# A change to a kernel

A Trainium2 kernel in Tile. Each change is traced through the code before it is run; then its result is given, and at the end why.

## The inputs

From the reference program:

~~~python
D_MODEL = 1024
BATCH = 1
SEQ = 256
DEPTH = 2
HEAD_DIM = 64
N_HEADS_DIFF = 4
N_HEADS_FOX = 4
N_HEADS_SB = 4
N_HEADS_DSA = 4
N_IDX_HEADS = 8
IDX_DIM = 64
TOPK_MAX = 256
ROPE_THETA = 500000.0
ROPE_DIM = HEAD_DIM // 4
Q_BLOCK = 128
D_FF = 2816
N_BRANCH = 4
NORM_EPS = 1e-6
SUBLN_EPS = 1e-5
W_DIFF = N_HEADS_DIFF * 2 * HEAD_DIM
W_FOX = N_HEADS_FOX * HEAD_DIM
W_SB = N_HEADS_SB * HEAD_DIM
W_DSA = N_HEADS_DSA * HEAD_DIM
IN_SPLITS = (
    W_DIFF, W_DIFF, W_DIFF,
    W_FOX, W_FOX, W_FOX, N_HEADS_FOX,
    W_SB, W_SB, W_SB,
    W_DSA, W_DSA, W_DSA, N_IDX_HEADS * IDX_DIM, IDX_DIM, N_IDX_HEADS,
)
IN_WIDTH = sum(IN_SPLITS)
DEPTH_2 = 1
CTX_LEN = 256
GRID_W = 64
H_A = 4
DK_A = 128
DV_A = 128
C_A = H_A * DV_A
SHORT_CONV = 5
CHUNK = 64
H_B = 8
N_B = 64
C_B = H_B * N_B
LORA_W = 64
LORA_A = 64
LORA_G = 128
A_COLS = 4 * C_A + 4 * H_A
B_COLS = 3 * C_B + 2 * LORA_W + 2 * LORA_A + LORA_G
IN_COLS = A_COLS + B_COLS + 2 * D_MODEL
N_GROUPS = 4
TOP_K = 2
def setup_inputs(seed=0):
    out = dict(first_inputs(seed))
    for name, value in second_inputs(seed + 1).items():
        if name != "x":
            out[name + "_2"] = value
    return out
def setup_inputs(seed=0):
    import zlib
    import numpy as np
    out = dict(_drawn_inputs(seed))
    spreads = {}
    factors = {'ffn1_norm': 3.379,
     'mix_norm': 2.924,
     'lam_q2': 7.79,
     'lam_k2': 3.192,
     'diff_gain': 5.582,
     'b_gate': 8.0,
     'ffn2_norm': 4.225,
     'ada_b_2': 5.162,
     'norm_mix_g_2': 3.646,
     'gdn_a_log_2': 3.123,
     'gdn_onorm_g_2': 7.61,
     'rwkv_w2_2': 6.528,
     'rwkv_a0_2': 8.0,
     'rwkv_k_k_2': 35.024,
     'rwkv_k_a_2': 4.048,
     'rwkv_lnx_g_2': 64.0,
     'rwkv_lnx_b_2': 64.0,
     'router_grp_b_2': 200.0,
     'router_exp_b_2': 56.832,
     'c_ctx_2': 4.399,
     'norm_ffn_g_2': 8.0,
     'router_grp_2': 4.484,
     'router_exp_2': 4.494,
     'moe_w_gate_2': 4.345,
     'moe_w_up_2': 4.003,
     'moe_w_down_2': 4.021}
    for name, (base, spread) in spreads.items():
        noise = np.random.default_rng([zlib.crc32(name.encode()), seed]).standard_normal(out[name].shape)
        drawn = base * np.exp(spread * noise) if base else spread * noise
        out[name] = __import__('jax').numpy.asarray(drawn.astype(out[name].dtype))
    for name, factor in factors.items():
        out[name] = (out[name] * factor).astype(out[name].dtype)
    return out
~~~

## The kernel

This version passes the check below. Parts that the changes do not touch are left out, as marked.

~~~python
import math
from contextlib import ExitStack, contextmanager, nullcontext
import concourse.bass as bass
import concourse.tile as tile
from concourse import mybir
F32 = mybir.dt.float32
F32R = mybir.dt.float32r
I32 = mybir.dt.int32
AF = mybir.ActivationFunctionType
OP = mybir.AluOpType
AX = mybir.AxisListType
PSUM = bass.MemoryType.PSUM
P = 128
T = 256
# ... lines 15 to 17 left out
class Weights:
    def __init__(self, pool, raw, nraw, part, npart, parts=None):
        self.pool, self.raw, self.nraw, self.part, self.npart = pool, raw, nraw, part, npart
        self.parts = parts or pool
# ... lines 22 to 25 left out
        self.ctx = ctx
        self.const = ctx.enter_context(tc.tile_pool(name="const", bufs=1))
        self.psum = ctx.enter_context(tc.tile_pool(name="ps", bufs=1, space=PSUM))
# ... lines 29 to 31 left out
        self.W = None
# ... lines 33 to 35 left out
        self.ident = c.tile([P, P], F32, name="ident")
        nc.gpsimd.affine_select(self.ident, self.ones, pattern=[[1, P]], base=0, channel_multiplier=-1,
                                compare_op=OP.is_equal, fill=0.0)
        self.mhalf = c.tile([P, 1], F32, name="mhalf")
        nc.vector.memset(self.mhalf, -0.5)
    def pool(self, name, side="left", bufs=1):
        return self.tc.tile_pool(name=name, bufs=bufs, side=side, reuse_waits="tile")
    @contextmanager
    def use(self, W=None, **banks):
        was = self.W, self.banks
        self.W, self.banks = W or self.W, dict(self.banks, **banks)
        yield
        self.W, self.banks = was
# ... lines 49 to 51 left out
    def ps(self, kind, shape, name):
        tag, bufs = self.banks[kind]
        return (self.psuma if tag in "aw" else self.psum).tile(shape, F32, tag=tag, name=name, bufs=bufs)
    def raw(self, src, shape, W=None):
        W = W or self.W
# ... lines 57 to 69 left out
        nc, W = self.nc, self.W
        shape = list(view.shape)
# ... lines 72 to 82 left out
        shape = list(ss.shape)
# ... lines 84 to 86 left out
        nc.gpsimd.tensor_tensor(r, v, self.mhalf.to_broadcast(shape), op=OP.pow)
# ... lines 88 to 91 left out
        self.nc.gpsimd.affine_select(m, m, pattern=[[step, P]], base=0, channel_multiplier=-step,
                                     compare_op=op, fill=fill)
# ... lines 94 to 97 left out
    def split(self, h, l, src, eng=None):
# ... lines 99 to 125 left out
    def rms(self, pool, x, t, eps, name="n", sq=None):
# ... lines 127 to 130 left out
    def norm_pair(self, pool, x, rs, A, B=None, keep=None, full=None):
        nc = self.nc
        keep = keep or self.np
# ... lines 134 to 167 left out
    def gates(self, pool, b, h, w_gate, bias, ths=None):
# ... lines 169 to 171 left out
                th = pool.tile([P, 4, T], F32, tag="th", name="th", bufs=3) if ths is None else ths[d // 4]
# ... lines 173 to 183 left out
    def branch(self, y, w_br, th, merged, first, ins=(), th_in=()):
# ... lines 185 to 230 left out
        self.k, self.items, self.at = k, [], {}
# ... lines 232 to 235 left out
        for name, _, n in self.items:
# ... lines 237 to 262 left out
class Block1:
# ... lines 264 to 278 left out
    def norm_T(self, *ahead):
        k = self.k
        with k.tc.tile_pool(name="nt", bufs=1, reuse_waits="tile") as p, k.use(s=k.banks["a"]):
# ... lines 282 to 292 left out
    def ffn(self, ahead_gain, w_gu, w_down, beside=None, after=None, tail=2, silu=False, wtp=None):
        k, nc = self.k, self.k.nc
        with k.tc.tile_pool(name="ffn", bufs=2, reuse_waits="tile") as fp:
# ... lines 296 to 392 left out
class Mixer(Block1):
    def setup(self):
# ... lines 395 to 398 left out
        with k.tc.tile_pool(name="mset", bufs=1, reuse_waits="tile") as p:
# ... lines 400 to 477 left out
    def proj_feat(self, h, w, start, nch, scale=None):
# ... lines 479 to 519 left out
    def logits(self, q, qo, kk, ko, b, t, fox=False, mask=None):
# ... lines 521 to 556 left out
        pt = k.ps("s", [P, 384], "ptp")
# ... lines 558 to 568 left out
        py = [k.ps("a", [P, 4, P], "py") for _ in range(2)]
# ... lines 570 to 611 left out
        py = k.ps("s", [P, T], "pyv")
# ... lines 613 to 620 left out
    def attn_soft(self, q, qo, kk, ko, v, voff, cq=None, masks=None):
# ... lines 622 to 651 left out
        pt = k.ps("s", [4, T], "ptc")
# ... lines 653 to 726 left out
    def mixer(self, l):
# ... lines 728 to 730 left out
        with k.tc.tile_pool(name="mix", bufs=1, reuse_waits="tile") as mp, ExitStack() as att:
# ... lines 732 to 779 left out
            with k.tc.tile_pool(name="wo", bufs=1, reuse_waits="tile") as wo, k.use(
# ... lines 781 to 789 left out
EMH = math.exp(-0.5)
class Block2:
    def __init__(self, k, a, rows, pool):
        self.k, self.a, self.R, self.cst = k, a, rows, pool
        tc, nc, ctx = k.tc, k.nc, k.ctx
# ... lines 795 to 799 left out
        for b in (0, 32):
            v = sel[b:b + 4].rearrange("p (a b) -> p a b", a=4)
            nc.gpsimd.affine_select(v, k.ones[b:b + 4].unsqueeze(1).to_broadcast([4, 4, P]),
                                    pattern=[[1, 4], [0, P]], base=0, channel_multiplier=-1,
                                    compare_op=OP.is_equal, fill=0.0)
            self.sel4.append(v)
        self.sel8 = sel[64:72].rearrange("p (a b) -> p a b", a=8)
        nc.gpsimd.affine_select(self.sel8, k.ones[64:72, 0:64].unsqueeze(1).to_broadcast([8, 8, 64]),
                                pattern=[[1, 8], [0, 64]], base=0, channel_multiplier=-1,
                                compare_op=OP.is_equal, fill=0.0)
        self.halves = c.tile([P, 2], F32, name="halves")
        nc.vector.memset(self.halves, 0.0)
        for q in range(4):
            nc.vector.memset(self.halves[32 * q:32 * q + 16, 0:1], 1.0)
        nc.vector.tensor_scalar(self.halves[:, 1:2], self.halves[:, 0:1], -1.0, 1.0, op0=OP.mult, op1=OP.add)
    def inverse(self, U, nb, size):
        k, nc = self.k, self.k.nc
# ... lines 817 to 829 stand in the diff
        nc.gpsimd.memset(Y.rearrange("p a b -> p (a b)")[:, 0:B * B:B + 1], 1.0)
        pr = pool.tile([P, B * B], F32, tag="inv", name="Pb", bufs=3)
        for i in range(B - 2, -1, -1):
            n = B - 1 - i
            prv = pr[:, :n * n].rearrange("p (j k) -> p j k", j=n)
            nc.vector.tensor_tensor(prv, W[:, i + 1:, i].unsqueeze(1).to_broadcast([P, n, n]),
                                    Y[:, i + 1:, i + 1:].rearrange("p k j -> p j k"), op=OP.mult)
            nc.vector.tensor_reduce(Y[:, i, i + 1:], prv, axis=AX.X, op=OP.add)
# ... lines 838 to 845 stand in the diff
        DT, DD = back
        st = [slice(32 * b, 32 * b + 32) for b in range(4)]
        diag = [slice(32 * b % size, 32 * b % size + 32) for b in range(4)]
        def bmm(tag, n, todo):
            ps = k.ps(tag, [P, B, n], "ps_inv")
            for j in range(B):
                for b, lhs, rhs in todo:
                    nc.tensor.matmul(ps[st[b], j], lhs[:, j], rhs[:, j], start=True, stop=True)
# ... lines 854 to 860 stand in the diff
        nc.vector.tensor_tensor(DD[:, :, 0:B], DD[:, :, 0:B], pd, op=OP.add)
# ... lines 862 to 880 stand in the diff
        Q = []
        for g in (slice(0, m), slice(m, B)):
            d = pool.tile([64, m, 64], F32, tag="t2", name="D", bufs=self.t2)
            nc.gpsimd.memset(d[st[0], :, 32:], 0.0)
            nc.vector.tensor_copy(d[st[0], :, 0:32], DD[st[0], g])
            nc.vector.tensor_copy(d[st[1], :, 32:], DD[st[1], g])
            nc.scalar.activation(d[st[1], :, 0:32], pd[st[1], g], AF.Copy)
            pq = k.ps("g", [P, m, 64], "ps_inv")
            for n in range(m):
                nc.tensor.matmul(pq[hi, n], U[lo, g.start + n, hi], d[:, n], start=True, stop=True)
            q = pool.tile([P, m, 64], F32, tag="t2", name="Q", bufs=self.t2)
            nc.vector.tensor_copy(q[hi], pq[hi])
            Q.append((g, q))
        for g, q in Q:
            px = k.ps("g", [P, m, 64], "ps_inv")
# ... lines 896 to 910 left out
        W = k.W
# ... lines 912 to 935 left out
            pad = pool.tile([P, 2, T + 4], F32, tag="t2", name="pad", bufs=self.t2)
# ... lines 937 to 957 left out
        ob = pool.tile([P, 4, T], F32, tag="l2b", name="l2b") if both else None
        for t, pt in self.tok_of(ft):
# ... lines 960 to 983 left out
    def gdn_proj(self, u, w, with_out):
        nc = self.k.nc
        cwr = self.R["gdn_conv_2"]
        cw = lambda base: (lambda tap, ch: cwr[:, tap * 12 + base + ch: tap * 12 + base + ch + 1])
        ab = self.keep.tile([16, 2, T], F32, name="ab")
        def ev_ab(i, m, pg):
            nc.scalar.activation(ab[:, 0], pg[:16, 0], AF.Copy)
            nc.vector.tensor_copy(ab[:, 1], rev(pg[:16, 0]))
        self.proj(u, w, 4 * A_C, 16, ev_ab)
        kc = self.conv(u, w, A_C, cw(4))
        vc = self.conv(u, w, 2 * A_C, cw(8))
        qc = self.conv(u, w, 0, cw(0)) if with_out else None
        return ab, qc, kc, vc
    def gdn(self, cols, s0, with_out, name, Sout=None):
        k, nc, pool = self.k, self.k.nc, self.pool
        ab, qT, kT, vc = cols
# ... lines 1000 to 1003 left out
        G = pool.tile([P, 2, 2, 4], F32, tag="G", name="G")
# ... lines 1005 to 1019 left out
        for dn in range(4):
# ... lines 1021 to 1027 left out
        for dn in range(4):
            nc.tensor.transpose(pcol[:, dn], gcT[:, dn], k.ident[:4, :4])
        col = pool.tile([P, 4, 4], F32, tag="col", name="col")
# ... lines 1031 to 1039 left out
        kds = pool.tile([P, 4, 4], F32, tag="kds", name="kds")
        nc.vector.tensor_tensor(kds, pgt, col, op=OP.subtract)
# ... lines 1042 to 1045 left out
            gr = pool.tile([4, 2, P], F32, tag="t2", name="gr", bufs=self.t2)
# ... lines 1047 to 1058 left out
        kd = pool.tile([P, 4, 4, P], F32, tag="kd", name="kd")
        for n in range(2):
            nc.gpsimd.tensor_tensor(kd[:, n], ktok[:, n], kds[:, n].unsqueeze(2).to_broadcast([P, 4, P]), op=OP.mult)
        for n, pt in self.tok_of(kTb):
            nc.vector.tensor_tensor(kd[:, 2 + n], pt, kds[:, 2 + n].unsqueeze(2).to_broadcast([P, 4, P]), op=OP.mult)
        if with_out:
            self.l2n(qT, 128.0 ** -0.5, [pool.tile([P, 4, P], F32, tag="t2", name="qtok", bufs=self.t2) for _ in range(2)],
                     False, True)
# ... lines 1067 to 1072 left out
        U = pool.tile([P, 4, 4, P], F32, tag="U", name="U")
        if with_out:
            qk = pool.tile([P, 4, 4, P], F32, tag="q8", name="qk")
        b4 = lambda ap: ap.unsqueeze(1).to_broadcast([P, 4, P])
        def factors(h):
            bb = k.ps("s", [P, 4, P], "bb")
            nc.tensor.matmul(bb, self.sel4[1][:, h], beT, start=True, stop=True)
            Eb = pool.tile([P, 4, P], F32, tag="t2", name="Eb", bufs=self.t2)
            nc.vector.tensor_tensor(Eb, bb, b4(self.nm_gt), op=OP.mult)
            gb = k.ps("s", [P, 4, P], "gb")
# ... lines 1083 to 1090 stand in the diff
            return h, E, Eb
        def products(h, E, Eb):
            pk = k.ps("g", [P, 4, P], "pk")
            for dn in range(4):
                kv = kTd[dn // 2][:, h, dn % 2 * P:dn % 2 * P + P]
                nc.tensor.matmul(pk[:, dn], kv, kv, start=True, stop=True)
            nc.vector.tensor_tensor(U[:, h], Eb, pk, op=OP.mult)
            if with_out:
                pq = k.ps("g", [P, 4, P], "pkq")
# ... lines 1100 to 1113 left out
        XT = self.inverse(U.rearrange("p a b c -> p (a b) c"), 16, P)
        XT = XT.rearrange("p (a b) c -> p a b c", a=4)
# ... lines 1116 to 1121 left out
                Sn = Sout if n == 1 else pool.tile([P, 4, 2, P], F32, tag="Sa", name="Sa")
# ... lines 1123 to 1127 left out
                    r = pool.tile([P, 4, P], F32, tag="t2", name="r", bufs=self.t2)
# ... lines 1129 to 1152 left out
        out = pool.tile([P, 2, 4, P], F32, tag="kd", name="go")
# ... lines 1154 to 1166 left out
            tmp = pool.tile([P, 4, P], F32, tag="t2", name="otm", bufs=self.t2)
# ... lines 1168 to 1173 left out
def revd(ap, dims):
    a = [list(z) for z in ap.ap]
    off = ap.offset
    for d in dims:
        s, n = a[d]
        off += s * (n - 1)
        a[d] = [-s, n]
    return bass.AP(tensor=ap.tensor, offset=off, ap=a)
class Rwkv(Block2):
    HB = 64
    MU = dict(r=0, k=4, v=8, w=12, a=13, g=14)
    def rwkv_setup(self):
        k, nc, a, R = self.k, self.k.nc, self.a, self.R
        c = self.cst
        self.ind = c.tile([P, 2], F32, name="ind")
        nc.vector.memset(self.ind, 0.0)
        for h in range(2):
            nc.vector.memset(self.ind[64 * h:64 * h + 64, h:h + 1], 1.0)
# ... lines 1192 to 1210 stand in the diff
        nc.vector.tensor_scalar(self.kah, R["rwkv_k_a_2"], 0.5, None, op0=OP.mult)
        nc.vector.tensor_scalar(self.kac, R["rwkv_k_a_2"], -0.5, 1.0, op0=OP.mult, op1=OP.add)
        self.W2 = c.tile([P, 512], F32, name="W2")
# ... lines 1214 to 1216 left out
    def shifted(self, u, w, start, nch, mu0, colmajor, out):
        k, nc, pool = self.k, self.k.nc, self.pool
        def evict(i, m, pg):
# ... lines 1220 to 1247 stand in the diff
        if with_out:
# ... lines 1249 to 1255 stand in the diff
            nc.vector.tensor_scalar(kk[:, p], kT[:, p], kkw[:, p:p + 1], None, op0=OP.mult)
            sq = pool.tile([P, T], F32, tag="cum", name="ksq", bufs=2)
            nc.gpsimd.tensor_tensor(sq, kk[:, p], kk[:, p], op=OP.mult)
            for t in range(2):
                nc.tensor.matmul(pss[:, t, 2 * p:2 * p + 2], sq[:, t * P:t * P + P], self.ind, start=True, stop=True)
        rk = k.rstd(pool, pss, 1.0, 1e-6, "kr")
# ... lines 1262 to 1268 stand in the diff
            nc.tensor.matmul(pb, self.sel8[:, 2 * p:2 * p + 2].rearrange("p a b -> p (a b)"), rkT, start=True, stop=True)
            nc.vector.tensor_tensor(kk[:, p], kk[:, p], pb, op=OP.mult)
        out = None
        for hf in range(2):
            SV = pool.tile([P, 2, 4, 4, 64], F32, tag="SV", name="SV")
            for d in range(2):
                vh = vT[:, 2 * hf:2 * hf + 2]
                if d == 1:
                    vr = pool.tile([P, 2, T], F32, tag="t2", name="vTb", bufs=self.t2)
                    nc.vector.tensor_copy(vr, rev(vh))
                    vh = vr
                for t in range(2):
                    pt = k.ps("s", [P, 2, P], "ptv")
                    for p in range(2):
                        nc.tensor.transpose(pt[:, p], vh[:, p, t * P:(t + 1) * P], k.ident)
# ... lines 1284 to 1310 stand in the diff
            p, pd = 2 * hf + pl, 2 * d + pl
            hs = slice(64 * d, 64 * d + 64)
            cs = slice(p * P, p * P + P)
            pw = k.ps("s", [P, 2, T], "pw")
            nc.tensor.matmul(pw[:, 0], self.W2[hs, cs], lo[hs, 0], start=True, stop=True)
            nc.tensor.matmul(pw[:, 1], self.A2[hs, cs], lo[hs, 1], start=True, stop=True)
            th = pool.tile([P, 2, T], F32, tag="t2", name="th", bufs=self.t2)
# ... lines 1318 to 1388 stand in the diff
                nc.tensor.matmul(pbon[:, t], q[:, t * P:t * P + P], self.ind, start=True, stop=True)
            nc.vector.tensor_copy(bon[:, :, 2 * pl:2 * pl + 2], pbon)
        last = None
        for pl in range(2):
            for d in range(2):
                BK = first(pl, d)
                if last is not None:
                    second(*last)
                last = pl, d, BK
            if with_out:
                bonus(pl)
# ... lines 1400 to 1406 stand in the diff
            yp = [k.ps("g", [P, 2, 2, 64], "yr") for _ in range(2)]
        def outputs(c, lhs, rhs, first, last):
            for d in range(2):
                cn = 3 - c if d else c
                for pl in range(2):
# ... lines 1412 to 1418 stand in the diff
            if S is not None:
                pa = k.ps("s", [P, 4, 64], "pa")
                for pd in range(4):
                    for b in (slice(0, 64), slice(64, P)):
# ... lines 1423 to 1438 stand in the diff
                for h in range(2):
                    b = slice(64 * h, 64 * h + 64)
                    nc.tensor.matmul(pS[b, pd], BKT[:, pd, c, b], SV[:, h, c, pd], start=True, stop=True)
# ... lines 1442 to 1448 stand in the diff
            else:
# ... lines 1450 to 1456 stand in the diff
        y = self.keep.tile([P, 2, 256], F32, tag="yrw", name="yrw")
        for h in range(2):
            nc.scalar.activation(y.rearrange("p t (a h b) -> p h t a b", h=2, b=64)[:, h], yp[h], AF.Copy)
        return lambda: self.rwkv_out(hf, y, gate, ob)
class Tail(Rwkv):
    NG, NE, FE = 4, 8, 256
# ... lines 1463 to 1472 left out
    def ada(self, pool, units, s, dst, keep=None, pace=(), after=()):
# ... lines 1474 to 1505 left out
        src = v[8 * i:8 * i + 8].rearrange("a b -> (a b)").unsqueeze(0).to_broadcast([P, D])
# ... lines 1507 to 1516 left out
    def gdn_out(self, o, oa):
        k, nc, pool = self.k, self.k.nc, self.pool
        ss = pool.tile([P, 2, 4], F32, tag="l2s", name="oss", bufs=2)
        for t in range(2):
            sq = pool.tile([P, 4, P], F32, tag="t2", name="osq", bufs=self.t2)
            for h in range(4):
                nc.scalar.activation(sq[:, h], o[:, t, h], AF.Square, accum_out=ss[:, t, h:h + 1])
        r = k.rstd(pool, ss, P, 1e-6, "or")
        for t in range(2):
            nc.vector.tensor_tensor(o[:, t], o[:, t], r[:, t].unsqueeze(2).to_broadcast([P, 4, P]), op=OP.mult)
        for h2 in range(2):
            pt = k.ps("s", [P, 2, T], "pt")
            for i in range(2):
                for t in range(2):
                    nc.tensor.transpose(pt[:, i, t * P:(t + 1) * P], o[:, t, 2 * h2 + i], k.ident)
            hs = slice(2 * h2, 2 * h2 + 2)
            nc.vector.scalar_tensor_tensor(oa[:, hs], pt, self.R["gdn_onorm_g_2"], oa[:, hs], op0=OP.mult, op1=OP.mult)
    def rwkv_gate(self, hf, bon, vT, sg):
        k, nc, pool, a = self.k, self.k.nc, self.pool, self.a
        cs = slice(256 * hf, 256 * hf + 256)
        g2 = pool.tile([P, 256], F32, tag="t2", name="g2", bufs=self.t2)
        nc.sync.dma_start(out=g2, in_=a["rwkv_g2_2"][0, :, cs])
        ln = pool.tile([P, 2, 256], F32, tag="t2", name="ln", bufs=self.t2)
        nc.gpsimd.dma_start(out=ln[:, 0], in_=bcast_ap(a["rwkv_lnx_g_2"][0, cs], 256))
        nc.gpsimd.dma_start(out=ln[:, 1], in_=bcast_ap(a["rwkv_lnx_b_2"][0, cs], 256))
        pg = k.ps("s", [P, 2, 256], "pgate")
# ... lines 1543 to 1548 left out
        G, Z = [pool.tile([P, 2, 256], F32, tag=n, name=n) for n in ("yg", "yz")]
        h4 = lambda ap: ap.rearrange("p t (h b) -> p t h b", b=64)
        row = lambda i: ln[:, i].unsqueeze(1).to_broadcast([P, 2, 256])
        nc.vector.tensor_tensor(G, row(0), pg, op=OP.mult)
        nc.vector.tensor_tensor(h4(Z), h4(pv), bon.unsqueeze(3).to_broadcast([P, 2, 4, 64]), op=OP.mult)
        nc.vector.tensor_tensor(Z, Z, row(1), op=OP.add)
        nc.vector.tensor_tensor(Z, Z, pg, op=OP.mult)
# ... lines 1556 to 1558 left out
        st, ss = [pool.tile([P, 8], F32, tag="st", name=n, bufs=2) for n in ("st", "sst")]
        h8 = lambda ap: ap.rearrange("p t (h b) -> p (t h) b", b=64)
        b8 = lambda ap: ap.unsqueeze(2).to_broadcast([P, 8, 64])
        nc.vector.tensor_reduce(st, h8(y), axis=AX.X, op=OP.add)
        nc.vector.tensor_scalar(st, st, 1.0 / 64, None, op0=OP.mult)
        nc.vector.tensor_tensor(h8(y), h8(y), b8(st), op=OP.subtract)
        sq = pool.tile([P, 2, 256], F32, tag="t2", name="ysq", bufs=self.t2)
# ... lines 1566 to 1594 left out
        nc.gpsimd.iota(self.riota, pattern=[[-1, 8]], base=8, channel_multiplier=0, allow_small_or_imprecise_dtypes=True)
        self.iota = pool.tile([P, P], F32, name="iota")
        nc.gpsimd.iota(self.iota, pattern=[[1, P]], base=0, channel_multiplier=0, allow_small_or_imprecise_dtypes=True)
# ... lines 1598 to 1607 left out
        for i, dst in zip((2, 3, 5), self.mrows):
# ... lines 1609 to 1611 left out
        ps = k.ps("a", [P, 2, 36], "prt")
# ... lines 1613 to 1616 left out
        nc.vector.tensor_tensor(lg, ps, self.rb.unsqueeze(1).to_broadcast([P, 2, 36]), op=OP.add)
        sel, gm = self.first_max(pool, lg[:, :, 0:4], 4, "g")
        slot = pool.tile([P, 2], F32, name="slot")
        pc = k.ps("s", [P, 3, 4], "pcnt")
        gt, one, s = self.cntm[:, 0], self.cntm[:, 1], sel.bitcast(F32R)
# ... lines 1622 to 1639 left out
        pg = pool.tile([P, 2], F32, name="gsum")
        nc.vector.tensor_reduce(pg, ge, axis=AX.X, op=OP.add)
# ... lines 1642 to 1665 left out
    def moe_gather(self, pool, base, xs, sel, slot):
        k, nc = self.k, self.k.nc
        NG = self.NG
# ... lines 1669 to 1690 left out
    def moe_pass(self, pool, base, tok, wx, x, weights):
        k, nc, a = self.k, self.k.nc, self.a
        NG, NE, FE = self.NG, self.NE, self.FE
# ... lines 1694 to 1780 left out
    def ctx_first(self):
# ... lines 1782 to 1787 left out
        with k.use(g=k.banks["s"]):
            with k.pool("cx", "right") as xp:
# ... lines 1790 to 1800 left out
                A, B = self.modulation(0, self.mC, R["norm_mix_g_2"], 0, 1)
# ... lines 1802 to 1807 left out
        with self.ctx_use():
            for i, c in enumerate(self.gdn_proj(u, a["w_in_2"][0], False)):
                self.ctx_store(i, c)
            for name in "vw":
                self.ctx_store(name, self.rwkv_part(name, u, a["w_in_2"][0], False, 2))
    @contextmanager
    def ctx_use(self):
        self.pool, self.t2 = self.cpool, 4
        with self.k.use(W=Weights(self.pool, 2048, 2, 1024, 2), g=self.k.banks["s"]):
            yield
# ... lines 1818 to 1824 stand in the diff
            self.ctx_store("k", self.rwkv_part("k", self.cu, self.a["w_in_2"][0], False))
        self.held.close()
    def ctx_load(self, names):
        out = []
# ... lines 1829 to 1836 stand in the diff
        k = self.k
        with k.use(g=k.banks["s"]):
            with k.pool("gcl", "right") as self.keep, k.pool("gc", "right") as self.pool:
# ... lines 1840 to 1846 stand in the diff
        xp = self.cxp
        with k.pool("ac", "right") as ap, k.use(W=Weights(xp, 1024, 3, 0, 0)):
# ... lines 1849 to 1866 left out
    def begin(self, x, pool):
        k, nc, a, R = self.k, self.k.nc, self.a, self.R
# ... lines 1869 to 1895 left out
    def mix(self, start):
        k, a = self.k, self.a
        w = a["w_in_2"][0]
        with ExitStack() as right, ExitStack() as left:
            gk = self.gk = right.enter_context(k.pool("gk", "right"))
            gf = right.enter_context(k.pool("gf", "right"))
            self.uf = gf.tile([P, KC, T], F32, name="uf")
# ... lines 1903 to 1906 left out
            oa = lu.tile([P, 4, T], F32, name="oa")
            ob = lu.tile([P, 4, T], F32, name="ob")
            k.regroup()
            G = dict(a=("a", 3), g=("a", 3), s=("a", 3), w=("w", 1))
            rk = left.enter_context(k.pool("rk"))
            rp = left.enter_context(k.pool("rp"))
            with k.use(W=wp):
                self.keep, self.pool, self.t2 = rk, rp, 4
                cols = self.rwkv_proj(u, w, True)
                with k.tc.high_priority(100000):
# ... lines 1917 to 1929 stand in the diff
        self.ths = self.dram.tile([P, 2 * KC, T], F32, name="ths")
        for d in range(0, 2 * KC, 2):
            pg = k.ps("w", [P, 2, T], "pg")
# ... lines 1933 to 1938 left out
            th = self.pool.tile([P, 2, T], F32, tag="gth", name="gth")
# ... lines 1940 to 2040 left out
def network(tc, out, a):
    with ExitStack() as ctx:
# ... lines 2043 to 2067 left out
        tail.dram = ctx.enter_context(tc.tile_pool(name="dr", bufs=1, space=bass.MemoryType.DRAM))
# ... lines 2069 to 2100 left out
_OUTS = [((1, 256, 1024), "float32")]
# ... lines 2102 to 2117 left out
~~~

## The check

Each version is built for the chip and then run in the instruction-level simulator with its race detector on. The run must end, and the outputs must be finite and agree with the reference within bounds. A version can fail by a data race, a semaphore race, a deadlock, NaN or inf, wrong values, a read of memory that it has not written, or a refusal by the build. The simulator fills memory that was never written with NaN and refuses most reads of bytes that still belong to an earlier tile. Tile gives a tile its slot at its first write; tiles of one tag take their slots in the order in which the code first writes them, while other ready work may be reordered; a deadlock over slots is found when the kernel is built.

## Change 1, to the kernel above

~~~diff
--- before.py
+++ after.py
@@ -817,13 +817,14 @@
         pool = self.pool
         B = 16
         assert nb == B
+        at = (lambda b: U) if size > 64 else (lambda b: U[b // 2])
         t = pool.tile([P, B, 32], F32, tag="t2", name="Ut", bufs=self.t2)
         for q in range(4):
             bs, cb = slice(32 * q, 32 * q + 32), 32 * q % size
             nc.vector.transpose(t[bs].rearrange("p a b -> p (a b)"),
-                                U[bs, :, cb:cb + 32].rearrange("p n (h c) -> p c h n", h=2))
+                                at(q)[bs, :, cb:cb + 32].rearrange("p n (h c) -> p c h n", h=2))
         W = pool.tile([P, B, B], F32, tag="inv", name="Ub", bufs=3)
-        nc.vector.tensor_scalar(W, t[:, :, 0:B], self.halves[:, 0:1], None, op0=OP.mult)
+        nc.scalar.activation(W, t[:, :, 0:B], AF.Copy, scale=self.halves[:, 0:1])
         nc.vector.scalar_tensor_tensor(W, t[:, :, B:], self.halves[:, 1:2], W, op0=OP.mult, op1=OP.add)
         Y = pool.tile([P, B, B], F32, tag="inv", name="Yb", bufs=3)
         nc.gpsimd.memset(Y, 0.0)
@@ -838,8 +839,8 @@
         back = []
         for i, yv in enumerate((Y.rearrange("p i j -> p j i"), Y)):
             t = pool.tile([P, B, 32], F32, tag="t2", name="Ye", bufs=self.t2)
-            for h in range(2):
-                nc.vector.tensor_scalar(t[:, :, B * h:B * h + B], yv, self.halves[:, h:h + 1], None, op0=OP.mult)
+            nc.vector.tensor_scalar(t[:, :, 0:B], yv, self.halves[:, 0:1], None, op0=OP.mult)
+            nc.scalar.activation(t[:, :, B:], yv, AF.Copy, scale=self.halves[:, 1:2])
             o = pool.tile([P, B, 32], F32, tag="Yc%d" % i, name="Yc")
             nc.vector.transpose(o.rearrange("p n (h c) -> p c h n", h=2), t.rearrange("p c (h n) -> p c h n", h=2))
             back.append(o)
@@ -854,7 +855,7 @@
             return ps
         Q = pool.tile([P, B, 32], F32, tag="t2", name="Q", bufs=self.t2)
         nc.gpsimd.memset(Q[:, :, B:], 0.0)
-        pq = bmm("g", B, [(b, U[st[b], :, diag[b]], DD[st[b], :, 0:B]) for b in range(4)])
+        pq = bmm("g", B, [(b, at(b)[st[b], :, diag[b]], DD[st[b], :, 0:B]) for b in range(4)])
         nc.vector.tensor_scalar(Q[:, :, 0:B], pq, self.halves[:, 1:2], None, op0=OP.mult)
         pd = bmm("s", B, [(b, DT[st[b]], Q[st[b], :, 0:B]) for b in range(4)])
         px = bmm("g", B, [(b, Q[st[b]], DT[st[b], :, B:]) for b in range(4)])
@@ -862,19 +863,19 @@
         nc.vector.tensor_tensor(DT[:, :, B:], DT[:, :, B:], px, op=OP.add)
         Q = pool.tile([P, B, 32], F32, tag="t2", name="Q", bufs=self.t2)
         off = [slice(diag[b].stop, diag[b].stop + 32) for b in range(4)]
-        pq = bmm("g", 32, [(b + 1, U[st[b], :, off[b]], DD[st[b]]) for b in (0, 2)])
+        pq = bmm("g", 32, [(b + 1, at(b)[st[b], :, off[b]], DD[st[b]]) for b in (0, 2)])
         nc.vector.tensor_copy(Q[st[1]], pq[st[1]])
         nc.scalar.activation(Q[st[3]], pq[st[3]], AF.Copy)
         for b in range(4):
             if b % 2:
-                nc.gpsimd.tensor_copy(U[st[b], :, diag[b]], DT[st[b]])
+                nc.gpsimd.tensor_copy(at(b)[st[b], :, diag[b]], DT[st[b]])
             else:
-                nc.scalar.activation(U[st[b], :, diag[b]], DT[st[b]], AF.Copy)
+                nc.scalar.activation(at(b)[st[b], :, diag[b]], DT[st[b]], AF.Copy)
         px = bmm("g", 32, [(b, Q[st[b + 1]], DT[st[b + 1]]) for b in (0, 2)])
         if size > 64:
             pd = bmm("s", 32, [(1, DT[st[1]], Q[st[1]])])
-        nc.vector.tensor_copy(U[st[0], :, off[0]], px[st[0]])
-        nc.scalar.activation(U[st[2], :, off[2]], px[st[2]], AF.Copy)
+        nc.vector.tensor_copy(at(0)[st[0], :, off[0]], px[st[0]])
+        nc.scalar.activation(at(2)[st[2], :, off[2]], px[st[2]], AF.Copy)
         if size == 64:
             return U
         lo, hi, m = slice(0, 64), slice(64, P), 8
@@ -1083,8 +1084,8 @@
             nc.tensor.matmul(gb, self.sel4[0][:, h], gcT, start=True, stop=True)
             E = pool.tile([P, 4, P], F32, tag="t2", name="E", bufs=self.t2)
             for dn in range(4):
-                nc.vector.tensor_scalar(E[:, dn], gb[:, dn], col[:, dn, h:h + 1], 0.0, op0=OP.subtract, op1=OP.min)
-            nc.scalar.activation(E, E, AF.Exp)
+                nc.scalar.activation(E[:, dn], gb[:, dn], AF.Relu, scale=-1.0, bias=col[:, dn, h:h + 1])
+            nc.scalar.activation(E, E, AF.Exp, scale=-1.0)
             nc.gpsimd.tensor_tensor(Eb, Eb, E, op=OP.mult)
             if with_out:
                 nc.gpsimd.tensor_tensor(E, E, b4(k.m_ge), op=OP.mult)
@@ -1192,19 +1193,21 @@
         self.reset = c.tile([P, T], F32, name="reset")
         nc.vector.memset(self.reset, 1.0)
         nc.vector.memset(self.reset[:, 0:T:64], 0.0)
-        self.mstr = c.tile([P, 64], F32, name="mstr")
-        self.minc = c.tile([P, 2, 64], F32, name="minc")
+        self.mask2 = c.tile([P, 2, 2, 64], F32, name="mask2")
         for h in range(2):
             b = slice(64 * h, 64 * h + 64)
             one = k.ones[b, 0:64]
-            nc.gpsimd.affine_select(self.mstr[b], one, pattern=[[1, 64]], base=0, channel_multiplier=-1,
-                                    compare_op=OP.is_gt, fill=0.0)
-            nc.gpsimd.affine_select(self.minc[b, 0], one, pattern=[[1, 64]], base=0, channel_multiplier=-1,
+            for d in range(2):
+                nc.gpsimd.affine_select(self.mask2[b, d, 0], one, pattern=[[1, 64]], base=0, channel_multiplier=-1,
+                                        compare_op=OP.is_gt, fill=0.0)
+            nc.gpsimd.affine_select(self.mask2[b, 0, 1], one, pattern=[[1, 64]], base=0, channel_multiplier=-1,
                                     compare_op=OP.is_ge, fill=0.0)
-            nc.gpsimd.affine_select(self.minc[b, 1], one, pattern=[[-1, 64]], base=63, channel_multiplier=-1,
+            nc.gpsimd.affine_select(self.mask2[b, 1, 1], one, pattern=[[-1, 64]], base=63, channel_multiplier=-1,
                                     compare_op=OP.is_ge, fill=0.0)
-        nv = c.tile([P, 12 + 15 + 16], F32, name="rwc")
-        self.mu = R["rwkv_mu_2"]
+        nv = c.tile([P, 24 + 2 * 15], F32, name="rwc")
+        self.mu1, self.muh = nv[:, 24:24 + 15], nv[:, 24 + 15:]
+        nc.vector.tensor_scalar(self.mu1, R["rwkv_mu_2"], -1.0, 1.0, op0=OP.mult, op1=OP.add)
+        nc.vector.tensor_scalar(self.muh, R["rwkv_mu_2"], 0.5, None, op0=OP.mult)
         self.w0h, self.a0h, self.kah, self.kac = nv[:, 0:8], nv[:, 8:16], nv[:, 16:20], nv[:, 20:24]
         nc.vector.tensor_scalar(self.w0h, R["rwkv_w0_2"], 0.5, None, op0=OP.mult)
         nc.vector.tensor_scalar(self.a0h, R["rwkv_a0_2"], 0.5, None, op0=OP.mult)
@@ -1220,28 +1223,29 @@
             pad = pool.tile([P, 2, T + 2], F32, tag="t2", name="pad2", bufs=self.t2)
             nc.gpsimd.memset(pad[:, :, 0:T + 2:T + 1], 0.0)
             for j in range(m):
-                src, dst = pg[:, j], pad[:, j, 1:T + 1]
+                src, dst, o = pg[:, j], pad[:, j, 1:T + 1], out[:, i + j]
                 if colmajor:
                     src = src.rearrange("p (r c) -> p c r", r=4)
                     dst = dst.rearrange("p (c r) -> p c r", r=4)
+                    o = o.rearrange("p (c r) -> p c r", r=4)
                 nc.scalar.activation(dst, src, AF.Copy)
-            x = pad[:, :m, 1:T + 1]
+                nc.scalar.activation(o, src, AF.Copy, scale=self.mu1[:, mu0 + i + j:mu0 + i + j + 1])
             s = pool.tile([P, 2, T], F32, tag="t2", name="shs", bufs=self.t2)
             nc.gpsimd.tensor_tensor(s[:, :m], pad[:, :m, 0:T], pad[:, :m, 2:T + 2], op=OP.add)
-            nc.vector.scalar_tensor_tensor(s[:, :m], s[:, :m], 0.5, x, op0=OP.mult, op1=OP.subtract)
             for j in range(m):
-                nc.vector.scalar_tensor_tensor(out[:, i + j], s[:, j], self.mu[:, mu0 + i + j:mu0 + i + j + 1],
-                                               pad[:, j, 1:T + 1], op0=OP.mult, op1=OP.add)
+                nc.vector.scalar_tensor_tensor(out[:, i + j], s[:, j], self.muh[:, mu0 + i + j:mu0 + i + j + 1],
+                                               out[:, i + j], op0=OP.mult, op1=OP.add)
         self.proj(u, w, start, nch * P, evict)
     def rwkv_part(self, name, u, w, colmajor, lows=3):
         start, n, tag = dict(v=(1024, 4, "vT"), k=(512, 4, "kTr"), w=(1536, lows, "lo"), r=(0, 4, "rT"))[name]
-        t = self.keep.tile([P, n, T], F32, name=tag)
-        self.shifted(u, w, 2064 + start, n, self.MU[name], colmajor, t)
+        t = self.keep.tile([P, n, 2, T] if name == "k" else [P, n, T], F32, name=tag)
+        self.shifted(u, w, 2064 + start, n, self.MU[name], colmajor, t[:, :, 1] if name == "k" else t)
         if name == "w":
             self.k.nc.scalar.activation(t[:, 0], t[:, 0], AF.Tanh)
         return t
     def rwkv_proj(self, u, w, colmajor):
-        return tuple(self.rwkv_part(name, u, w, colmajor) for name in "vkwr")
+        t = {name: self.rwkv_part(name, u, w, colmajor) for name in "wkrv"}
+        return tuple(t[name] for name in "vkwr")
     def rwkv(self, cols, S0, with_out, name, Sout=None, ob=None):
         k, nc, pool, R = self.k, self.k.nc, self.pool, self.R
         vT, kT, lo, rT = cols
@@ -1249,7 +1253,7 @@
             sg = lo[:, 2]
             nc.scalar.activation(sg, sg, AF.Tanh, scale=0.5)
             nc.vector.tensor_scalar(sg, sg, 0.5, 0.5, op0=OP.mult, op1=OP.add)
-        kk = pool.tile([P, 4, T], F32, tag="kk", name="kk")
+        kkT, kk, kT = kT, kT[:, :, 0], kT[:, :, 1]
         kkw = R["rwkv_k_k_2"]
         pss = k.ps("s", [P, 2, 8], "pss")
         for p in range(4):
@@ -1262,7 +1266,7 @@
         prk = k.ps("s", [72, T], "prk")
         for t in range(2):
             nc.tensor.matmul(prk[64:72, t * P:t * P + P], rk[:, t], k.ident, start=True, stop=True)
-        rkT = pool.tile([72, T], F32, tag="rkT", name="rkT")[64:72]
+        rkT = pool.tile([P, T], F32, tag="cum", name="rkT", bufs=2)[64:72]
         nc.vector.tensor_copy(rkT, prk[64:72])
         for p in range(4):
             pb = k.ps("s", [P, T], "pbk")
@@ -1284,27 +1288,30 @@
                     for q in range(2):
                         for h in range(2):
                             i = pt[64 * q:64 * q + 64, :, 64 * h:64 * h + 64]
-                            o = SV[64:128, h, 2 * t + q, 2 * d:2 * d + 2]
+                            o = SV[64 - 64 * h:128 - 64 * h, h, 2 * t + q, 2 * d:2 * d + 2]
                             if h == 0:
                                 nc.scalar.activation(o, i, AF.Copy)
                             else:
                                 nc.vector.tensor_copy(o, i)
-            out = self.rwkv_half(hf, kT, rT, lo, kk, SV, None if S0 is None else S0[:, hf],
+            out = self.rwkv_half(hf, kkT, rT, lo, SV, None if S0 is None else S0[:, hf],
                            with_out, name + str(hf), None if Sout is None else Sout[:, hf], vT, ob, out)
         if with_out:
             out()
-    def rwkv_half(self, hf, kT, rT, lo, kk, SV, S0, with_out, name, Sout, vT, ob, before):
+    def rwkv_half(self, hf, kkT, rT, lo, SV, S0, with_out, name, Sout, vT, ob, before):
         k, nc, pool, R = self.k, self.k.nc, self.pool, self.R
         na = 2 if with_out else 1
         nb = 3 if with_out else 4
         AR = pool.tile([P, 4, 4, na, 64], F32, tag="AR", name="AR")
         BKT = pool.tile([P, 4, nb, P], F32, tag="BKT", name="BKT")
-        U = pool.tile([P, 16, 64], F32, tag="U", name="Ur")
+        UM = [pool.tile([P, 16, na, 64], F32, tag="UM%d" % h, name="UM") for h in range(2)]
         R1 = pool.tile([P, 4, 4, 64], F32, tag="R1", name="R1")
         gam = pool.tile([P, 4, 4], F32, tag="gam", name="gam")
-        Mr = None
+        hb = (slice(0, 64), slice(64, P))
+        eps = []
+        for i in range(2):
+            eps.append(pool.tile([P, 4, 65], F32, tag="ep%d" % i, name="ep"))
+            nc.gpsimd.memset(eps[i][:, :, 0:1], 1.0)
         if with_out:
-            Mr = pool.tile([P, 4, 2, 4, 64], F32, tag="Mr", name="Mr")
             bon = pool.tile([P, 2, 4], F32, tag="bon", name="bon")
         kds = {}
         def first(pl, d):
@@ -1318,71 +1325,66 @@
             j = 4 * d + p
             nc.scalar.activation(th[:, 0], pw[:, 0], AF.Tanh, scale=0.5, bias=self.w0h[:, j:j + 1])
             nc.scalar.activation(th[:, 1], pw[:, 1], AF.Tanh, scale=0.5, bias=self.a0h[:, j:j + 1])
-            kd = pool.tile([P, T], F32, tag="kd%d" % d, name="kdr", bufs=2)
-            nc.vector.tensor_scalar(kd, th[:, 1], self.kah[:, p:p + 1], self.kac[:, p:p + 1],
+            f = pool.tile([P, 2, T], F32, tag="t2", name="f", bufs=self.t2)
+            X = pool.tile([P, 2, T], F32, tag="X%d" % d, name="X")
+            nc.vector.tensor_scalar(f[:, 1], th[:, 1], self.kah[:, p:p + 1], self.kac[:, p:p + 1],
                                     op0=OP.mult, op1=OP.add)
-            nc.gpsimd.tensor_tensor(kd, kd, kT[:, p], op=OP.mult)
-            kds[pl, d] = kd
-            nc.vector.tensor_scalar(th, th, 0.5, 0.5, op0=OP.mult, op1=OP.add)
-            nc.gpsimd.tensor_tensor(th[:, 1], th[:, 1], kk[:, p], op=OP.mult)
+            nc.scalar.activation(f[:, 0], th[:, 1], AF.Copy, scale=0.5, bias=0.5)
+            nc.scalar.activation(th[:, 0], th[:, 0], AF.Copy, scale=0.5, bias=0.5)
+            for h in range(2):
+                o = X[hb[h]]
+                nc.gpsimd.tensor_tensor(o if h == 0 else revd(o, (1,)), f[hb[h]], kkT[hb[h], p], op=OP.mult)
+            kds[pl, d] = X
             cum = pool.tile([P, T], F32, tag="cum", name="cum", bufs=2)
             nc.vector.tensor_tensor_scan(cum, self.reset, th[:, 0] if d == 0 else rev(th[:, 0]), 0.0,
                                          op0=OP.mult, op1=OP.add)
-            ee = pool.tile([P, 2, 4, 64], F32, tag="t2", name="ee", bufs=self.t2)
-            ep, em = ee[:, 0], ee[:, 1]
+            ep, em = eps[d], th[:, 1].rearrange("p (c t) -> p c t", t=64)
             cum4 = cum.rearrange("p (c t) -> p c t", t=64)
-            nc.scalar.activation(ep, cum4, AF.Exp, scale=-EMH)
+            nc.scalar.activation(ep[:, :, 1:], cum4, AF.Exp, scale=-EMH)
             nc.scalar.activation(em, cum4, AF.Exp, scale=EMH)
-            nc.vector.tensor_copy(gam[:, :, pd], ep[:, :, 63])
+            nc.scalar.activation(gam[:, :, pd], cum4[:, :, 63], AF.Exp, scale=-EMH)
             def nat(ap):
                 v = ap.rearrange("p (c t) -> p c t", t=64)
                 return v if d == 0 else revd(v, (1, 2))
-            kkd = nat(kk[:, p])
-            aa = AR[:, pd, :, 0]
-            nc.vector.scalar_tensor_tensor(aa[:, :, 1:], kkd[:, :, 1:], -1.0, ep[:, :, :63],
+            nc.vector.scalar_tensor_tensor(AR[:, pd, :, 0], nat(kkT[:, p, 0]), -1.0, ep[:, :, 0:64],
                                            op0=OP.mult, op1=OP.mult)
-            nc.vector.tensor_scalar(aa[:, :, 0:1], kkd[:, :, 0:1], -1.0, None, op0=OP.mult)
             if with_out:
                 rv = rT[:, p].rearrange("p (c t) -> p c t", t=64)
                 if d == 0:
-                    nc.gpsimd.tensor_tensor(AR[:, pd, :, 1], rv, ep, op=OP.mult)
+                    nc.gpsimd.tensor_tensor(AR[:, pd, :, 1], rv, ep[:, :, 1:], op=OP.mult)
                 else:
-                    nc.gpsimd.tensor_tensor(AR[:, pd, :, 1], revd(rv, (1,)), revd(ep, (2,)), op=OP.mult)
+                    nc.gpsimd.tensor_tensor(AR[:, pd, :, 1], revd(rv, (1,)), revd(ep[:, :, 1:], (2,)), op=OP.mult)
             BK = pool.tile([P, 4, 2, 64], F32, tag="t2", name="BK", bufs=self.t2)
-            nc.vector.tensor_tensor(BK[:, :, 0], nat(th[:, 1]), em, op=OP.mult)
-            nc.vector.tensor_tensor(BK[:, :, 1], nat(kd), em, op=OP.mult)
+            Xn = X.rearrange("p j (c t) -> p j c t", t=64)
+            nc.vector.tensor_tensor(BK.rearrange("p c j t -> p j c t"), Xn if d == 0 else revd(Xn, (2, 3)),
+                                    em.unsqueeze(1).to_broadcast([P, 2, 4, 64]), op=OP.mult)
             return BK
         def second(pl, d, BK):
             pd = 2 * d + pl
-            bs = [slice(0, 64), slice(64, P)]
+            fl = lambda h, c: BK[hb[h], c].rearrange("p a b -> p (a b)")
             pms = [k.ps("g", [P, 4, na, 64], "pm") for _ in range(2)]
             for c in range(4):
-                for b, pm in zip(bs, pms):
-                    nc.tensor.matmul(pm[:, c].rearrange("p a b -> p (a b)"),
-                                     BK[b, c].rearrange("p a b -> p (a b)"),
-                                     AR[b, pd, c].rearrange("p a b -> p (a b)"), start=True, stop=True)
-            for h, (b, pm) in enumerate(zip(bs, pms)):
-                ms = self.mstr[:, :].unsqueeze(1)
-                Mak = pool.tile([P, 4, 64], F32, tag="Mak", name="Mak", bufs=2)
-                nc.vector.tensor_tensor(Mak[64:128], pm[64:128, :, 0], ms[64:128].to_broadcast([64, 4, 64]),
-                                        op=OP.mult)
-                nc.vector.tensor_tensor(U[b, 4 * pd:4 * pd + 4], pm[0:64, :, 0],
-                                        ms[0:64].to_broadcast([64, 4, 64]), op=OP.mult)
-                if with_out:
-                    nc.vector.tensor_tensor(Mr[:, pd, h], pm[:, :, 1],
-                                            self.minc[:, d].unsqueeze(1).to_broadcast([P, 4, 64]), op=OP.mult)
-                p1 = k.ps("s", [P, 4, 64], "p1")
+                for h, pm in enumerate(pms):
+                    nc.tensor.matmul(pm[:, c].rearrange("p a b -> p (a b)"), fl(h, c),
+                                     AR[hb[h], pd, c].rearrange("p a b -> p (a b)"), start=True, stop=True)
+            p1 = k.ps("s", [P, 4, 64], "p1")
+            for h, pm in enumerate(pms):
+                nc.vector.tensor_tensor(UM[h][:, 4 * pd:4 * pd + 4], pm,
+                                        self.mask2[:, d, 0:na].unsqueeze(1).to_broadcast([P, 4, na, 64]), op=OP.mult)
+                v = hb[1 - h]
                 for c in range(4):
-                    nc.tensor.matmul(p1[b, c], Mak[64:128, c], SV[64:128, h, c, pd], start=True, stop=True)
-                nc.scalar.activation(R1[b, :, pd], p1[b], AF.Copy)
+                    nc.tensor.matmul(p1[hb[h], c], UM[h][v, 4 * pd + c, 0], SV[v, h, c, pd], start=True, stop=True)
+            nc.scalar.activation(R1[:, :, pd], p1, AF.Copy)
             pt = k.ps("s", [P, nb, P], "pbt")
             for c in range(nb):
-                nc.tensor.transpose(pt[:, c], BK[:, c].rearrange("p a b -> p (a b)"), k.ident)
+                for h in range(2):
+                    nc.tensor.transpose(pt[:, c, hb[h]], fl(h, c), k.ident[hb[h], hb[h]])
             nc.scalar.activation(BKT[:, pd], pt, AF.Copy)
         def bonus(pl):
             p = 2 * hf + pl
             q = pool.tile([P, T], F32, tag="cum", name="bq", bufs=2)
-            nc.gpsimd.tensor_tensor(q, kds[pl, 0], kds[pl, 1], op=OP.add)
+            for h, b in enumerate(hb):
+                nc.gpsimd.tensor_tensor(q[b], kds[pl, 0][b, 1 - h], kds[pl, 1][b, 1 - h], op=OP.add)
             nc.vector.scalar_tensor_tensor(q, q, R["rwkv_r_k_2"][:, p:p + 1], rT[:, p], op0=OP.mult, op1=OP.mult)
             pbon = k.ps("s", [P, 2, 2], "bon")
             for t in range(2):
@@ -1400,7 +1402,7 @@
         second(*last)
         if before is not None:
             before()
-        XT = self.inverse(U, 16, 64)
+        self.inverse([um[:, :, 0] for um in UM], 16, 64)
         if with_out:
             gate = self.rwkv_gate(hf, bon, vT, lo[:, 2])
         if with_out:
@@ -1412,7 +1414,6 @@
                     for h in range(2):
                         nc.tensor.matmul(yp[h][64 * (cn % 2):64 * (cn % 2) + 64, cn // 2, pl], lhs(h, 2 * d + pl),
                                          rhs(h, 2 * d + pl), start=first and pl == 0, stop=last and pl == 1)
-        hb = (slice(0, 64), slice(64, P))
         S = S0
         for c in range(4):
             rhs = R1[:, c]
@@ -1423,16 +1424,16 @@
                         nc.tensor.matmul(pa[b, pd], AR[b, pd, c, 0], S[b, pd], start=True, stop=True)
                 rhs = pool.tile([P, 4, 64], F32, tag="rhs", name="rhs")
                 nc.vector.tensor_tensor(rhs, pa, R1[:, c], op=OP.add)
-            px = [k.ps("s" if with_out else "g", [P, 4, 64], "psa") for _ in range(2)]
+            px = k.ps("s" if with_out else "g", [P, 4, 64], "psa")
             for pd in range(4):
                 for h, b in enumerate(hb):
-                    nc.tensor.matmul(px[h][0:64, pd], XT[b, 4 * pd + c], rhs[b, pd], start=True, stop=True)
-            nc.scalar.activation(SV[0:64, 0, c], px[0][0:64], AF.Copy)
-            nc.vector.tensor_copy(SV[0:64, 1, c], px[1][0:64])
+                    nc.tensor.matmul(px[b, pd], UM[h][b, 4 * pd + c, 0], rhs[b, pd], start=True, stop=True)
+            nc.scalar.activation(SV[0:64, 0, c], px[0:64], AF.Copy)
+            nc.vector.tensor_copy(SV[64:P, 1, c], px[64:P])
             if with_out:
                 outputs(c, lambda h, pd: AR[hb[h], pd, c, 1], lambda h, pd: S[hb[h], pd], c == 0, False)
             if c == 3 and with_out:
-                outputs(c, lambda h, pd: Mr[:, pd, h, c], lambda h, pd: SV[:, h, c, pd], False, True)
+                outputs(c, lambda h, pd: UM[h][:, 4 * pd + c, 1], lambda h, pd: SV[:, h, c, pd], False, True)
                 break
             pS = k.ps("s", [P, 4, 64], "pSr")
             for pd in range(4):
@@ -1442,7 +1443,7 @@
             if c == 3:
                 Sn = Sout
             else:
-                Sn = pool.tile([P, 4, 64], F32, tag="Sr", name="Sr", bufs=3)
+                Sn = pool.tile([P, 4, 64], F32, tag="Sr", name="Sr", bufs=2)
             gb = gam[:, c].unsqueeze(2).to_broadcast([P, 4, 64])
             if S is None:
                 nc.vector.tensor_tensor(Sn, pS, gb, op=OP.mult)
@@ -1450,7 +1451,7 @@
                 nc.vector.tensor_tensor(Sn, pS, S, op=OP.add)
                 (nc.vector if with_out else nc.gpsimd).tensor_tensor(Sn, Sn, gb, op=OP.mult)
             if with_out:
-                outputs(c, lambda h, pd: Mr[:, pd, h, c], lambda h, pd: SV[:, h, c, pd], False, False)
+                outputs(c, lambda h, pd: UM[h][:, 4 * pd + c, 1], lambda h, pd: SV[:, h, c, pd], False, False)
             S = Sn
         if not with_out:
             return
@@ -1818,7 +1819,8 @@
     def ctx_store(self, name, c):
         self.ctx[name] = None
         if c is not None:
-            self.ctx[name] = self.dram.tile(list(c.shape), F32, name="c" + c.name)
+            c = c[:, :, 1] if name == "k" else c
+            self.ctx[name] = self.dram.tile(list(c.shape), F32, name="c%s" % name)
             self.k.nc.sync.dma_start(out=self.ctx[name], in_=c)
     def ctx_late(self):
         with self.ctx_use(), self.k.behind(self.k.last_mm):
@@ -1829,8 +1831,9 @@
         for i in names:
             d, t = self.ctx[i], None
             if d is not None:
-                t = self.keep.tile(list(d.shape), F32, name="cl%s" % i)
-                self.k.nc.sync.dma_start(out=t, in_=d)
+                n = list(d.shape)
+                t = self.keep.tile(n[:2] + [2] + n[2:] if i == "k" else n, F32, name="cl%s" % i)
+                self.k.nc.sync.dma_start(out=t[:, :, 1] if i == "k" else t, in_=d)
             out.append(t)
         return out
     def ctx_second(self):
@@ -1840,7 +1843,7 @@
                 self.t2 = 6
                 self.gdn(self.ctx_load(range(4)), None, False, "gc", Sout=self.Sa)
             with k.pool("rcl", "right") as self.keep, k.pool("rc", "right") as self.pool:
-                self.t2 = 6
+                self.t2 = 5
                 self.rwkv(self.ctx_load("vkw") + [None], None, False, "rc", Sout=self.Sb)
     def ada_rest(self):
         k, nc = self.k, self.k.nc
@@ -1917,13 +1920,13 @@
                     self.rwkv(cols, self.Sb, True, "rl", None, ob)
                 with k.use(**G), k.pool("gp", "right") as self.pool:
                     self.keep, self.t2 = gk, 2
+                    gcols = self.gdn_proj(self.uf, w, True)
                     self.gdn_z(self.uf, w, oa)
-                    gcols = self.gdn_proj(self.uf, w, True)
             proj.close()
-            with k.pool("gm", "right") as self.pool, k.use(W=Weights(gf, 512, 4, 0, 0), **G):
+            with k.pool("gm", "right") as self.pool, k.use(W=Weights(gf, 512, 3, 0, 0), **G):
                 self.t2 = 4
+                self.gdn_out(self.gdn(gcols, self.Sa, True, "gl"), oa)
                 self.gates_ahead(a["w_in_2"][0][:, 3984:6032])
-                self.gdn_out(self.gdn(gcols, self.Sa, True, "gl"), oa)
         return oa, ob
     def gates_ahead(self, w):
         k, nc = self.k, self.k.nc
~~~

### Trace

1. Hunks in order.
- `inverse`: `at(b)` picks `U` or `U[b // 2]`; two scalings by `halves` move to ScalarE; the level reads and write-backs go through `at`.
- `factors`: subtract/min becomes `Relu` with a bias pointer, then `Exp` with scale -1; reads PSUM `gb`.
- `rwkv_setup`: `mask2` replaces `mstr` and `minc`; `nv` widens to 54 columns for `mu1` and `muh`.
- `shifted`: ScalarE writes `out`, then VectorE adds into it.
- `rwkv_part`, `rwkv_proj`: the k tile becomes [P,4,2,T]; order "wkrv".
- `rwkv`: `kk` lives in that tile; `rkT` joins tag "cum"; the v half of `SV` depends on h.
- `rwkv_half`: `UM0/1`, `ep0/1`, `X0/1`, `f` in "t2"; one `p1` and one `px` for both heads; per-head transposes into `pt`; "Sr" bufs 2.
- `ctx_store`, `ctx_load`: k slice.
- `t2` 6 to 5; `gdn_proj` and `gdn_z` reordered; `gates_ahead` moved; weight slots 4 to 3.

2. Scalings and `factors`. `halves` is an fp32 [P,1] SBUF pointer, and the Trainium skill (ScalarE: Activation LUTs) allows scale and bias as per-partition pointers. relu(col - gb) equals -min(gb - col, 0), so `Exp` with scale -1 gives the old value. For size 128 `at` returns `U` as before. The arithmetic is unchanged.

3. Setup and `shifted`. Columns 24:39 and 39:54 are 15 wide each and fill `24 + 2 * 15`. `mask2[b, d, 0]` is written for both d, and `[b, 0, 1]`, `[b, 1, 1]` complete the tile. The old value was (0.5s - x)mu + x, which is s(0.5mu) + x(1 - mu). `o` is rearranged like `dst`, so `out` holds x(1 - mu) in `pad` order before the add. Both forms agree.

4. Unwritten halves. `kT[:, :, 1]` is written by `shifted` or by the `ctx_load` DMA. `kk[:, p]`, index 0, is written by the `tensor_scalar` with `kkw` before `sq` reads it. `ctx_store` copies only index 1. `eps[i][:, :, 0:1]` is memset and `ep[:, :, 1:]` is written by `Exp`, so `ep[:, :, 0:64]` is whole. Its leading 1.0 reproduces the removed `aa[:, :, 0:1]` line. `em` overwrites `th[:, 1]` after both writes of `f` have read it. No read here precedes its writer.

5. Head layout. For h=0, `X` is [a·kk, kd]; for h=1 `revd(o, (1,))` swaps it to [kd, a·kk]. So `pm` for h=0 has the b rows at 0:64 and the k rows at 64:128, and h=1 is the reverse. `at(q)` for q=0,1 reads `UM[0]` partitions 0:64 and for q=2,3 `UM[1]` partitions 64:128, the b rows in both cases. With `v = hb[1 - h]` the k rows meet `SV[64 - 64 * h:128 - 64 * h, h]`, which is 64:128 for h=0 and 0:64 for h=1. The solved part lands in `SV[0:64, 0, c]` and `SV[64:P, 1, c]`. `bonus` reads index `1 - h`, kd for both heads. The layouts match.

6. Slots. Is there a cycle?
- "t2", 4 slots: `first(0,0)` takes th, f, BK; `first(0,1)` takes th, then f. That fifth tile needs the slot of the first f, whose last readers are the `X` products of trip (0,0), or of the first th, whose last reader is the `BK` product of that trip. BK(0,0) stays until `second`, so at most four are live at BK(0,1).
- `X0`, one slot: with output X(1,0) waits for the adds of `bonus(0)`, which are traced before it and need only X(0,0), X(0,1) and a "cum" slot.
- "cum", 2 slots: `rkT` is last read by the `pb` matmuls, before any `cum`.
- "Sr", 2 slots: with output, Sn for c=0,1,2. Sn2 takes the slot of Sn0, whose readers `pa`, `outputs` and `Sn1 = pS + S` all belong to c=1.
No cycle appears in these tags. The weight-slot code behind `Weights(gf, 512, 3, 0, 0)` is left out, and the SBUF total cannot be formed.

7. `p1`. The shape [P,4,64] fp32 is 1024 bytes per partition, one bank. For h=0 the operands start at partition 64 and the output is `p1[0:64, c]`. For h=1 they start at partition 0 and the output is `p1[64:128, c]`. These are two row tiles writing one bank. The Trainium skill (PSUM — Partial Sum Buffer) quotes the vendor that different row tiles cannot access one bank at once without software ordering. Its measurements show collisions per bank and quadrant, and different quadrants running clean for engine pairs. Quadrants 0-1 and 2-3 are disjoint here, and the unchanged `pa[b, pd]` lines have the same shape of access. Every matmul has `start=True, stop=True`, so cleared bits harm nothing. On the quadrant rule this closes; on the whole-bank wording it stays possible.

8. `px`. The writes are `px[b, pd]` from row tile b, in disjoint quadrants as in step 7. The reads are ScalarE on `px[0:64]` and VectorE on `px[64:P]`, also in disjoint quadrants, and Tile serializes two engines on one bank of a tile. This one is ordered.

9. `pt` in `second`. The new line is `nc.tensor.transpose(pt[:, c, hb[h]], fl(h, c), k.ident[hb[h], hb[h]])`. `pt` is [P, nb, P] fp32, 1536 bytes for nb=3 and 2048 for nb=4, one bank. `fl(h, c)` is [64,128] on partitions `hb[h]`, so the output is [128,64].
- c=0, h=0: operands on partitions 0:64, writes partitions 0:128, bytes 0:256.
- c=0, h=1: operands on partitions 64:128, writes partitions 0:128, bytes 256:512.
- c=1: bytes 512:768, then 768:1024.
- Last c of nb=4: bytes 1536:1792, then 1792:2048.
The two row tiles alternate and both cover all four quadrants of the same bank. The old transpose used all 128 rows as one tile. Does anything order the pair? Both read `BK` and `k.ident`, which are ready before the first, so no wait lies between them. Tile gives two TensorE instructions queue order only. The Trainium skill (TensorE: Matmul & The Clock Gate) states that matmuls in different row groups start about 4 ns apart and run concurrently, so queue order does not separate the writes. The PSUM page cited in step 7 says two engines on disjoint columns of one bank and quadrant still collide, and that writes from two row tiles of TensorE in one tiling mode into one bank and quadrant do too. `pms` keeps one tile per head, but `pt` does not. This is a bank conflict, first met in `second(0, 0, BK)` of the first `rwkv` call.

10. Reorderings. `gdn_proj` and `gdn_z` both read `self.uf` and write different tiles. `gates_ahead` writes `ths` and does not feed `gdn`. Their order changes no value in the printed lines.

11. Weighing. Values, initialization and the traced slots close in steps 2 to 6. A build refusal for space or slots would come first, but it rests on lines left out. The `p1` sharing of step 7 is only possible. The `pt` transposes of step 9 conflict on every schedule, since two row tiles write one bank and the same quadrants with no semaphore between them. The forecast is a data race on that PSUM bank.

Verdict before the run: it fails with a data race (chance of passing: 22 in 100).

### Result

The version failed with a data race.

~~~text
PsumBankConflict: PSUM bank conflict (core 0): PE WRITE(pbt_7138) and the earlier PE WRITE(pbt_7138) both use PSUM bank 0, partitions 0-31, and nothing orders them: the earlier instruction is PE instruction #4898 and engine PE is only synchronized with PE instructions through #4883. PSUM collision: two Tensor Engine matmuls from different row tiles (stationary operands at SBUF partitions 0 and 64, tiling mode 64x128) write the same PSUM bank quadrant (partitions 0-127 and 0-127) without ordering. The PE array runs different row tiles of one tiling mode concurrently; on trn2 this is NRT error 1004 (PSUM_COLLISION) at 4 or more fp32 columns per matmul and silently wrong sums at 1-2 columns.
Prior Instruction I-7139 :  PE Matmult out=[dt.float32@pbt_7138_set:[[512, 128], [1, 64]]] in=[dt.float32@ident_66_set:[[128, 64], [1, 64]], dt.float32@BK_7093_set:[[512, 64], [1, 128]]] start_tensor_calc=True stop_tensor_calc=True is_transpose=True tile_size=(64, 128) tile_position=(0, 0) 
Current Instruction I-7140 :  PE Matmult out=[dt.float32@pbt_7138_set+64:[[512, 128], [1, 64]]] in=[dt.float32@ident_66_set+8256:[[128, 64], [1, 64]], dt.float32@BK_7093_set+32768:[[512, 64], [1, 128]]] start_tensor_calc=True stop_tensor_calc=True is_transpose=True tile_size=(64, 128) tile_position=(64, 0) 
~~~

## Trying a fix

Step 9 found this: the message's PE writes to `pbt_7138`, from tile positions (0, 0) and (64, 0), are its c=0 head pair, `+64` being `hb[1]`'s columns. One 128-row transpose per c writes the same [P, 128] block without a second row tile.

~~~diff
--- before.py
+++ after.py
@@ -1378,6 +1378,5 @@
             pt = k.ps("s", [P, nb, P], "pbt")
             for c in range(nb):
-                for h in range(2):
-                    nc.tensor.transpose(pt[:, c, hb[h]], fl(h, c), k.ident[hb[h], hb[h]])
+                nc.tensor.transpose(pt[:, c], BK[:, c].rearrange("p a b -> p (a b)"), k.ident)
             nc.scalar.activation(BKT[:, pd], pt, AF.Copy)
         def bonus(pl):
~~~

Head h occupies partitions `hb[h]` of `BK`, so the full transpose puts its columns at `hb[h]` of `pt` exactly as the pair did, swapped blocks included. No tile, slot or space total changes. `p1`, `px` and `pa` keep disjoint quadrants per row tile, so they need no mend. The remaining risk is a later fault that this one hid, such as the half-partition Pool writes of `X` or wrong values; a pass is the likelier result. Chance of passing: 80 in 100.

The patched version passed the check.

The run confirms that the paired row-tile writes of `pt` were the only fault the check found; the patched version was not run on a chip. The patch cures it by leaving one row tile and adds no ordering. It gives up the per-head split of this transpose and keeps the change's other hunks, none of which a run tested alone.

## Why change 1 failed

The rule that decides is in the PSUM page cited in step 7: row tiles of one tiling mode run concurrently and may not write one bank quadrant unordered; here the disjoint columns did not help. Before the change each `pt[:, c]` came from one transpose over all 128 rows, so no second row tile existed to collide with.

A chip would be harmed: that page measures error 1004 at 4 or more fp32 columns per matmul, and each transpose of the pair writes 64.

The trace in hindsight. Step 9 decided it, and its alternating row tiles and full partition range hold. Step 8 claims too much: "This one is ordered" holds for the ScalarE and VectorE reads of `px`, while its writes from the two row tiles have queue order only. The second suspicion, `p1` in step 7, stands unchanged in the patched version, as do `px` and `pa`; their row tiles write disjoint quadrants, which the checker accepts. The pass does not settle the vendor's whole-bank wording that step 7 quotes. Step 6 left the weight slots and the SBUF total open on left-out lines; the build succeeded, which closes both. The message does not name the call, so "first met in `second(0, 0, BK)` of the first `rwkv` call" is likely, not shown.

To carry over. When a 128-row matmul or transpose is split by input partitions into row tiles, list the bank and the output quadrants of each piece. Pieces from different row tiles of one tiling mode that share a bank and a quadrant can collide even in disjoint columns unless a wait or an explicit drain orders the writes; queue order alone does not.
